# A change to a kernel

A Trainium2 kernel in Tile. Each change is traced through the code before it is run; then its result is given, and at the end why.

## The inputs

From the reference program:

~~~python
D_MODEL = 1024
BATCH = 1
SEQ = 2048
DEPTH = 1
CHUNK = 64
RWKV_HEADS = 16
RWKV_HEAD_DIM = 64
RWKV_WIDTH = RWKV_HEADS * RWKV_HEAD_DIM
DECAY_LORA = 64
ICLR_LORA = 64
S5_GROUPS = 32
S5_GROUP_DIM = 16
S5_WIDTH = S5_GROUPS * S5_GROUP_DIM
S5_STATE = 64
SHIFT_WIDTH = 3 * RWKV_WIDTH + DECAY_LORA + ICLR_LORA
IN_WIDTH = SHIFT_WIDTH + RWKV_WIDTH + 2 * S5_WIDTH + 2 * D_MODEL
SPLIT_POINTS = (SHIFT_WIDTH,
                SHIFT_WIDTH + RWKV_WIDTH,
                SHIFT_WIDTH + RWKV_WIDTH + S5_WIDTH,
                SHIFT_WIDTH + RWKV_WIDTH + 2 * S5_WIDTH,
                SHIFT_WIDTH + RWKV_WIDTH + 2 * S5_WIDTH + D_MODEL)
RWKV_SPLITS = (RWKV_WIDTH, 2 * RWKV_WIDTH, 3 * RWKV_WIDTH, 3 * RWKV_WIDTH + DECAY_LORA)
RMS_EPS = 1e-6
LNX_EPS = 64e-5
DT_MIN = 1e-3
DT_MAX = 1e-1
kernel_name = 'rwkv7_s5_gated_hybrid_block'
_first_inputs = setup_inputs
_narrow_inputs = setup_inputs
~~~

The reference program's inputs, by name, type and shape:

~~~text
x: float32 [1, 2048, 1024]
norm_g: float32 [1, 1024]
w_in: float32 [1, 1024, 7296]
mu_shift: float32 [1, 3200]
w0: float32 [1, 1024]
w_up: float32 [1, 64, 1024]
a0: float32 [1, 1024]
a_up: float32 [1, 64, 1024]
k_k: float32 [1, 1024]
k_a: float32 [1, 1024]
r_k: float32 [1, 16, 64]
lnx_g: float32 [1, 1024]
lnx_b: float32 [1, 1024]
lam_re: float32 [1, 32, 64]
lam_im: float32 [1, 32, 64]
log_dt: float32 [1, 32]
b_re: float32 [1, 32, 64, 16]
b_im: float32 [1, 32, 64, 16]
c_re: float32 [1, 32, 16, 64]
c_im: float32 [1, 32, 16, 64]
d_skip: float32 [1, 32, 16]
w_glu: float32 [1, 512, 1024]
b_glu: float32 [1, 1024]
p_a: float32 [1, 1024, 1024]
p_b: float32 [1, 512, 1024]
w_out: float32 [1, 1024, 1024]
final_g: float32 [1024]
~~~

## The kernel

This version passes the check below. Parts that the changes do not touch are left out, as marked.

~~~python
import math
from itertools import chain
from contextlib import ExitStack
import concourse.bass as bass
import concourse.tile as tile
from concourse import mybir
from concourse._compat import with_exitstack
from concourse.masks import make_identity
F32 = mybir.dt.float32
F32R = mybir.dt.float32r
AF = mybir.ActivationFunctionType
ALU = mybir.AluOpType
PSUM = bass.MemoryType.PSUM
DRAM = bass.MemoryType.DRAM
P = 128
T = 2048
D = 1024
NP = 8
TB = 512
NTB = T // TB
C = 64
NC = TB // C
G = 32
GB = 4
SC = 8
NCH = T // SC
EH = math.exp(-0.5)
MAGIC = 12582912.0
RATE = 6.9
SKIP = ()
SOLVE = 3
P1 = 13
P2 = 21
TAIL = 1.5
# ... lines 35 to 38 left out
    def __init__(self, eng):
        self.eng, self.chain, self.due = eng, iter(()), 0
    def step(self):
        if self.due and next(self.chain, 0) == 0:
            self.due = 0
        self.due = max(self.due - 1, 0)
    def catch_up(self, left=0):
        while self.due > left:
            self.step()
    def __getattr__(self, name):
        f = getattr(self.eng, name)
        def call(*a, **kw):
            r = f(*a, **kw)
            self.step()
            return r
        return call
# ... lines 55 to 86 left out
):
    nc = tc.nc
    pe, act, pool, sp = nc.tensor, nc.scalar, nc.gpsimd, nc.sync
# ... lines 90 to 94 left out
    const = ctx.enter_context(tc.tile_pool(name="const", bufs=1))
    wp = ctx.enter_context(tc.tile_pool(name="wp", bufs=2))
    psg = ctx.enter_context(tc.tile_pool(name="psg", bufs=2, space=PSUM))
    psm = ctx.enter_context(tc.tile_pool(name="psm", bufs=3, space=PSUM))
    dram = ctx.enter_context(tc.tile_pool(name="dram", bufs=1, space=DRAM))
    def dtile(name, shape):
        return dram.tile(shape, F32, tag=name, name=name)
# ... lines 102 to 109 left out
    def ctile(name, shape, dt=F32):
        return const.tile(shape, dt, tag=name, name=name)
    ident = ctile("ident", [P, P])
    make_identity(nc, ident)
    cen = ctile("cen", [P, P])
    ones = wp.tile([P, 4, P], F32, tag="raw", name="ones")[:, 0, :]
# ... lines 116 to 135 left out
    prows = wp.tile([P, 4, P], F32, tag="raw", name="prows")[0:101, 0, :]
# ... lines 137 to 141 left out
        sp.dma_start(out=prows[o:o + n, :], in_=s.rearrange("(n p) -> n p", p=P))
        o += n
    pps = psm.tile([P, 512], F32, tag="m", name="pps")
# ... lines 145 to 156 left out
    def mu(i):
        return prm[:, i:i + 1]
    def omm(i):
        return pd[:, i:i + 1]
    def col(base, i, tl=None):
        tl = prm if tl is None else tl
        return tl[:, base + i:base + i + 1]
    def dma_w(src, nk, name):
        raws = []
        for a in range(0, nk, 4):
            raw = wp.tile([P, 4, P], F32, tag="raw", name=f"raw_{name}_{a}")
            pool.dma_start(out=raw, in_=src[a * P:(a + 4) * P, :].rearrange("(k p) c -> p k c", p=P))
            raws.append(raw)
        return raws
    rest_ = []
    def split_later(hi, lo, src):
        act.copy(hi, src)
        rest_.append(lambda: dve.tensor_tensor(out=lo, in0=src, in1=hi.bitcast(F32), op=ALU.subtract))
    def split_w(raw, name, later=False):
        hi = wp.tile([P, 4, P], F32R, tag="whi", bufs=3, name=f"whi_{name}")
        lo = wp.tile([P, 4, P], F32R, tag="wlo", bufs=3, name=f"wlo_{name}")
        (split_later if later else split)(hi, lo, raw)
        return hi, lo
    def load_w(src, nk, name):
        return [split_w(raw, f"{name}_{i}") for i, raw in enumerate(dma_w(src, nk, name))]
    def gemm_g(ps, w, xs, nk, n=2):
        xhi, xlo = xs
        for k in range(nk):
            hi, lo = w[k // 4]
            pe.matmul(ps, hi[:, k % 4, :], xhi[:, k, :], start=(k == 0), stop=False)
            pe.matmul(ps, hi[:, k % 4, :], xlo[:, k, :], start=False, stop=False)
            pe.matmul(ps, lo[:, k % 4, :], xhi[:, k, :], start=False, stop=(k == nk - 1))
            if k % n == n - 1:
                yield 3 * n
    def gemm(ps, w, xs, nk):
        for _ in gemm_g(ps, w, xs, nk):
            pass
    def split(hi, lo, src, scale=None):
        if scale is None:
            act.copy(hi, src)
            dve.tensor_tensor(out=lo, in0=src, in1=hi.bitcast(F32), op=ALU.subtract)
        else:
            act.activation(out=hi, in_=src, func=AF.Copy, scale=scale)
            dve.scalar_tensor_tensor(out=lo, in0=src, scalar=scale, in1=hi.bitcast(F32), op0=ALU.mult, op1=ALU.subtract)
    phr = ctx.enter_context(ExitStack())
    hp = phr.enter_context(tc.tile_pool(name="hp", bufs=2, side="right"))
    zp = phr.enter_context(tc.tile_pool(name="zp", bufs=3, side="right"))
    gp = phr.enter_context(tc.tile_pool(name="gp", bufs=2, side="right"))
    ph1 = ExitStack()
    if True:
        one = ph1.enter_context(tc.tile_pool(name="one", bufs=1))
        phu = ExitStack()
        u1 = phu.enter_context(tc.tile_pool(name="u1", bufs=1, side="right"))
        sm = ph1.enter_context(tc.tile_pool(name="sm", bufs=3))
        pst = phu.enter_context(tc.tile_pool(name="pst", bufs=2, space=PSUM))
        pso = phu.enter_context(tc.tile_pool(name="pso", bufs=1, space=PSUM))
        drx = ph1.enter_context(tc.tile_pool(name="drx", bufs=2, space=DRAM))
        carry = one.tile([P, 25], F32, tag="carry", name="carry")
        pool.memset(carry, 0.0)
        phup = ExitStack()
        up = phup.enter_context(tc.tile_pool(name="up", bufs=2))
        ust = up.tile([P, NP, C], F32, tag="ust", bufs=1, name="ust")
        pool.memset(ust, 0.0)
        HS = (slice(0, 64), slice(64, 128))
        def drain(g):
            for _ in g:
                pass
        selr = one.tile([P, 32], F32, tag="selr", name="selr")
# ... lines 225 to 227 left out
        onec = one.tile([P, 1], F32, tag="onec", name="onec")
        pool.memset(onec, 1.0)
        def c3(t):
            return t.rearrange("p (c t) -> p c t", t=C)
        H, XW, XA, Z, GT, U = {}, {}, {}, {}, {}, {}
        def phase_a(tb, early):
            hhi = hp.tile([P, 8, TB], F32R, tag="hhi", name=f"hhi{tb}")
            hlo = hp.tile([P, 8, TB], F32R, tag="hlo", name=f"hlo{tb}")
            H[tb] = (hhi, hlo)
            def front(j, xs):
                t0 = tb * TB + j * P
                ss = sm.tile([P, 2], F32, tag="ss", name=f"ss_{tb}_{j}")
                for q in range(2):
                    if early:
                        xf = zp.tile([P, TB], F32, tag="rk"[q], name=f"x_{tb}_{j}_{q}")
                    else:
                        xf = gp.tile([P, TB], F32, tag="xh", name=f"x_{tb}_{j}_{q}")
# ... lines 245 to 247 left out
                for q in range(2):
                    junk = psm.tile([P, 512], F32, tag="m", name=f"junk_{tb}_{j}_{q}")
# ... lines 250 to 257 left out
            def back(j, xs):
                pss = []
                for q in range(2):
                    ps = psm.tile([P, 4, P], F32, tag="m", name=f"tps_{tb}_{j}_{q}")
                    for i in range(4):
                        pe.transpose(ps[:, i, :], xs[q][:, i * P:(i + 1) * P], ident)
                    pss.append(ps)
                    xv = xs[q].rearrange("p (k c) -> p k c", c=P)
                    dve.tensor_tensor(out=xv, in0=ps, in1=prm[:, 93 + 4 * q:97 + 4 * q].unsqueeze(2).to_broadcast([P, 4, P]), op=ALU.mult)
                for q in range(2):
                    split_later(hhi[:, 4 * q:4 * q + 4, j * P:(j + 1) * P], hlo[:, 4 * q:4 * q + 4, j * P:(j + 1) * P], xs[q].rearrange("p (k c) -> p k c", c=P))
# ... lines 269 to 285 left out
        def shift(ps, dst, ci):
            act.activation(out=dst, in_=ps, func=AF.Copy, scale=omm(ci))
            def rest():
                dve.scalar_tensor_tensor(out=dst[:, 1:TB], in0=ps[:, 0:TB - 1], scalar=mu(ci), in1=dst[:, 1:TB], op0=ALU.mult, op1=ALU.add)
                dve.scalar_tensor_tensor(out=dst[:, 0:1], in0=carry[:, ci:ci + 1], scalar=mu(ci), in1=dst[:, 0:1], op0=ALU.mult, op1=ALU.add)
                act.copy(carry[:, ci:ci + 1], ps[:, TB - 1:TB])
            rest_.append(rest)
        late = []
        YA, YL = set(), set()
        DONE = dict(r=0, v=0)
        units = [(p, tb) for half in range(2) for p in range(NP) for tb in (2 * half, 2 * half + 1)]
        NU = len(units)
        def flush():
            for _ in range(len(late)):
                late.pop(0)()
        def settle():
            for _ in range(len(rest_)):
                rest_.pop(0)()
        class Job:
            def __init__(self, src, tbs, name, fin):
                self.src, self.tbs, self.name, self.fin = src, tbs, name, fin
                self.raws, self.w, self.bg, self.end, self.pre, self.need = None, [], None, None, None, None
            def dma(self):
                if self.raws is None:
                    self.raws = dma_w(self.src, 8, self.name)
            def split(self, i):
                self.dma()
                while len(self.w) <= i:
                    self.w.append(split_w(self.raws[len(self.w)], f"{self.name}_{len(self.w)}", True))
            def run(self):
                pss = [psg.tile([P, TB], F32, tag="g", name=f"p{self.name}_{tb}") for tb in self.tbs]
# ... lines 317 to 341 left out
        LEFT = [0]
        def stream(js):
# ... lines 344 to 375 left out
            settle()
        def with_bg(js, g, gap, end=True):
            def spaced():
                for _ in g:
                    for _ in range(gap):
                        yield
            b = spaced()
            for j in js:
                j.bg = b
            if end:
                js[-1].end = b
            return js
        def lora(tbs):
            def fin(tb, ps):
                zl = gp.tile([P, TB], F32, tag="sq", name=f"zl{tb}")
                shift(ps, zl, 24)
                XW[tb] = hp.tile([P, TB], F32R, tag="xw", name=f"xw{tb}")
                XA[tb] = hp.tile([P, TB], F32R, tag="xa", name=f"xa{tb}")
                def more():
                    act.activation(out=zl[0:64], in_=zl[0:64], func=AF.Tanh)
                    act.copy(XA[tb][64:128], zl[64:128])
                    act.copy(XW[tb][0:64], zl[0:64])
                    def last():
                        dve.tensor_tensor(out=XA[tb][0:64], in0=zl[64:128], in1=XA[tb][64:128].bitcast(F32), op=ALU.subtract)
                        dve.tensor_tensor(out=XW[tb][64:128], in0=zl[0:64], in1=XW[tb][0:64].bitcast(F32), op=ALU.subtract)
                    rest_.append(last)
# ... lines 402 to 405 left out
        def rkv(p, tbs):
            jobs = []
            for i, key in enumerate(("r", "k", "v")):
                def fin(tb, ps, i=i, key=key):
                    dst = zp.tile([P, TB], F32, tag=key, bufs=4 if key == "v" else 3, name=f"z{key}{tb}_{p}")
                    shift(ps, dst, i * 8 + p)
                    rest_.append(lambda: Z.__setitem__((p, tb, key), dst))
                j = Job(w_in[:, i * D + p * P:i * D + (p + 1) * P], tbs, f"{key}{p}{tbs[0]}", fin)
                last = units.index((p, tbs[-1]))
                j.need = lambda key=key, last=last: last - (4 if key == "v" else 3) < DONE["v" if key == "v" else "r"]
                jobs.append(j)
            return jobs
        base = {"u": 4224, "ga": 3200, "gb": 4736, "ma": 5248, "mb": 6272}
        def extra(kind, i, tbs):
            c0 = base[kind] + i * P
            def fin(tb, ps):
                nm = f"{kind}{i}_{tb}"
                t = gp.tile([P, TB], F32, tag="sq", name="ex" + nm)
                if kind == "gb" or kind == "ga":
                    act.activation(out=t, in_=ps, func=AF.Tanh, scale=0.5)
                    def rest():
                        GA.add((kind, i, tb))
                        dve.scalar_tensor_tensor(out=t, in0=t, scalar=1.0, in1=ps, op0=ALU.add, op1=ALU.mult)
                        pool.dma_start(out=(gb_d if kind == "gb" else ga_d)[tb][i * P:(i + 1) * P, :], in_=t)
# ... lines 430 to 440 left out
        def load_ya(tb):
            hhi = hp.tile([P, 8, TB], F32R, tag="hhi", name=f"yhi{tb}")
            hlo = hp.tile([P, 8, TB], F32R, tag="hlo", name=f"ylo{tb}")
            H[NTB + tb] = (hhi, hlo)
            raws = []
            for k in range(9):
                while k < 8 and (k, tb) not in YA:
                    yield
                if k < 8:
                    raws.append(gp.tile([P, TB], F32, tag="xh", name=f"yraw{tb}_{k}"))
# ... lines 451 to 460 left out
        def stage_a(m, tbs):
            sgs = {}
            def pre():
                for tb in tbs:
                    sgs[tb] = gp.tile([P, TB], F32, tag="sq", name=f"sg{m}_{tb}")
                    sp.dma_start(out=sgs[tb], in_=sa_d[tb][m * P:(m + 1) * P, :])
            def fin(key, ps):
                tb = key - NTB
                dve.scalar_tensor_tensor(out=sgs[tb], in0=sgs[tb], scalar=1.0, in1=ps, op0=ALU.add, op1=ALU.mult)
                sp.dma_start(out=pa_d[tb][m * P:(m + 1) * P, :], in_=sgs[tb])
# ... lines 471 to 474 left out
        LW = {}
        GA = set()
        def lora_dma(p):
            lraw = wp.tile([P, 2, P], F32, tag="lraw", bufs=1, name=f"lraw_{p}_{len(LW)}")
            for i, src in enumerate((w_up, a_up)):
                for j in range(2):
                    sp.dma_start(out=lraw[64 * j:64 * j + 64, i, :], in_=src[0, :, p * P:(p + 1) * P])
            return lraw
        def lora_w(p, half, lraw):
            n = f"_{p}_{half}"
            lhi = wp.tile([P, 2, P], F32R, tag="lhi", bufs=1, name="lhi" + n)
            llo = wp.tile([P, P], F32R, tag="llo", bufs=1, name="llo" + n)
            act.copy(lhi, lraw)
            for j in range(2):
                dve.tensor_tensor(out=llo[HS[j]], in0=lraw[HS[j], j, :], in1=lhi[HS[j], j, :].bitcast(F32), op=ALU.subtract)
            LW[p, half] = (lhi, llo)
        def prep1(p, tb):
            n = f"_{p}_{tb}"
            r, k, v = Z[p, tb, "r"], Z[p, tb, "k"], Z.pop((p, tb, "v"))
            xw, xa = XW[tb], XA[tb]
            u = U[p, tb] = dict(v=v)
            lhi, llo = LW[p, tb // 2]
            psi = psm.tile([P, TB], F32, tag="m", name="psi" + n)
            pe.matmul(psi, lhi[:, 1, :], xa, start=True, stop=False)
            pe.matmul(psi, llo[64:128, :], xa[64:128, :], start=False, stop=True)
            th = u1.tile([P, TB], F32, tag="tha", name="tha" + n)
            act.activation(out=th, in_=psi, func=AF.Tanh, bias=col(33, p, pd), scale=0.5)
            psw = psm.tile([P, TB], F32, tag="m", name="psw" + n)
            pe.matmul(psw, lhi[:, 0, :], xw, start=True, stop=False)
            pe.matmul(psw, llo[0:64, :], xw[0:64, :], start=False, stop=True)
            g = u1.tile([P, TB], F32, tag="G", name="G" + n)
            act.activation(out=g, in_=psw, func=AF.Tanh, bias=col(25, p, pd), scale=0.5)
            yield
            act.activation(out=g, in_=g, func=AF.Copy, bias=-EH / 2, scale=-EH / 2)
            sq = gp.tile([P, TB], F32, tag="sq", name="sq" + n)
            kh = u1.tile([P, TB], F32, tag="kh", name="kh" + n)
            act.activation(out=kh, in_=th, func=AF.Identity, bias=col(49, p, pd), scale=col(41, p, pd))
            yield
            act.activation(out=sq, in_=k, func=AF.Square, scale=col(41, p))
            dve.tensor_tensor_scan(out=g, data0=smask.rearrange("p c t -> p (c t)"), data1=g, initial=0.0, op0=ALU.mult, op1=ALU.add)
            yield
            dve.scalar_tensor_tensor(out=th, in0=th, scalar=1.0, in1=k, op0=ALU.add, op1=ALU.mult)
            eg = u1.tile([P, TB], F32, tag="eG", name="eG" + n)
            act.activation(out=eg, in_=g, func=AF.Exp)
            en = g
            act.activation(out=en, in_=g, func=AF.Exp, scale=-1.0)
            yield
            pss = psm.tile([P, TB], F32, tag="m", name="pss" + n)
            for c in range(NC):
                for h in range(2):
                    pe.matmul(pss[HS[h], c:c + 1], sq[HS[h], c * C:(c + 1) * C], onec[HS[h], :], start=True, stop=True)
            dve.tensor_tensor(out=kh, in0=k, in1=kh, op=ALU.mult)
            dd = sm.tile([P, NC], F32, tag="dd", name="dd" + n)
            dve.tensor_scalar(out=dd, in0=pss[:, 0:NC], scalar1=1e-24, scalar2=None, op0=ALU.max)
            dve.reciprocal(dd, dd)
            yield
            bk = u1.tile([P, NC, 3, C], F32, tag="BK", name="BK" + n)
            dve.tensor_tensor(out=bk[:, :, 1, :], in0=c3(kh), in1=c3(en), op=ALU.mult)
            dve.scalar_tensor_tensor(out=kh, in0=r, scalar=col(57, p), in1=kh, op0=ALU.mult, op1=ALU.mult)
            yield
            dve.scalar_tensor_tensor(out=bk[:, :, 0, :], in0=c3(th), scalar=col(41, p, pd2), in1=c3(en), op0=ALU.mult, op1=ALU.mult)
            act.copy(bk[:, :, 2, :], bk[:, :, 0, :])
            yield
            dec = sm.tile([P, NC, 1], F32, tag="dec", name="dec" + n)
            dve.tensor_copy(dec, c3(eg)[:, :, C - 1:C])
            ar = up.tile([P, NC, 2 * C], F32, tag="AR", bufs=3, name="AR" + n)
            dve.scalar_tensor_tensor(out=ar[:, :, 1:C], in0=c3(k)[:, :, 1:C], scalar=col(49, p, pd2), in1=c3(eg)[:, :, 0:C - 1], op0=ALU.mult, op1=ALU.mult)
            dve.tensor_scalar(out=ar[:, :, 0:1], in0=c3(k)[:, :, 0:1], scalar1=col(49, p, pd2), scalar2=None, op0=ALU.mult)
            yield
            pool.tensor_tensor(out=ar[:, :, C:2 * C], in0=c3(r), in1=c3(eg), op=ALU.mult)
            u.update(rk=kh, dec=dec, dd=dd, bk=bk, ar=ar)
            DONE["r"] += 1
            yield
        def post1(p, tb):
            n = f"_{p}_{tb}"
            u = U[p, tb]
            po = u["po"]
            y = u1.tile([P, TB], F32, tag="y", name="y" + n)
            act.copy(y, po)
            u["y"] = y
        def post1b(p, tb):
            n = f"_{p}_{tb}"
            u = U[p, tb]
            sq = u1.tile([P, TB], F32, tag="ysq", name="ysq" + n)
            act.activation(out=sq, in_=u["y"], func=AF.Square)
            u["ysq"] = sq
            gt = GT[p, tb] = gp.tile([P, TB], F32, tag="gt", bufs=1, name="gt" + n)
            sp.dma_start(out=gt, in_=ga_d[tb][p * P:(p + 1) * P, :])
        def bcast2(dst, src):
            for h in range(2):
                sp.dma_start(out=dst[HS[h]], in_=src[h].partition_broadcast(64))
        def sums(a, b, i):
            ps = psm.tile([P, TB], F32, tag="m", name=f"sums{i}")
# ... lines 568 to 571 left out
            rows = u1.tile([P, TB], F32, tag="ysq", name=f"rows{i}")
            yield
            sd = drx.tile([4, TB], F32, tag="sd", name=f"sd{i}")
            sd2 = drx.tile([2, TB], F32, tag="sd2", name=f"sd2{i}")
# ... lines 576 to 581 left out
            if b:
                cmp_ = sm.tile([P, 8], F32, tag="cmp", name=f"cmp{i}")
                sp.dma_start(out=cmp_, in_=sd[0:2].rearrange("r (a b) -> (r a) b", b=8))
            if a:
                rkb = U[a]["rkb"] = u1.tile([P, TB], F32, tag="rkv", bufs=3, name=f"rkb{i}")
                bcast2(rkb, sd[2:4])
            yield
            if b:
# ... lines 590 to 592 left out
                rs = U[b]["rs"] = u1.tile([P, TB], F32, tag="ysq", name=f"rs{i}")
# ... lines 594 to 614 left out
        def prep2(p, tb):
# ... lines 616 to 618 left out
            at = up.tile([P, NC, 2, 2 * C], F32, tag="AT", name="AT" + n)
            ld = drx.tile([2, 2, NC, 32, 32], F32, tag="ld", name="ld" + n)
            for c2 in range(NC // 4):
                pas = [psm.tile([P, 4, 2 * C], F32, tag="m", name=f"A{n}_{c2}_{h}") for h in range(2)]
# ... lines 623 to 640 left out
            ix = u1.tile([P, 32, 32], F32, tag="IX", name="IX" + n)
# ... lines 642 to 644 left out
            bt = up.tile([P, NC, 2, C], F32, tag="BT", name="BT" + n)
            for h in range(2):
                pb = psm.tile([P, NC, C], F32, tag="m", name=f"pb{n}_{h}")
# ... lines 648 to 651 left out
            su = up.tile([P, NC, P], F32, tag="SU", name="SU" + n)
            u.update(su=su, at=at, bt=bt)
            pv = psm.tile([P, NC, C], F32, tag="m", name="pv" + n)
# ... lines 655 to 662 left out
            rf = u1.tile([P, 8, 32], F32, tag="RF", name="RF" + n)
            tm = u1.tile([P, 8, 32], F32, tag="TM", name="TM" + n)
# ... lines 665 to 668 left out
            def solve():
                for s in range(31):
                    na, nt = s // 4 + 1, 31 - s
                    raw_dve.tensor_tensor(
                        out=tm[:, 0:na, 0:nt], in0=rf[:, 0:na, s:s + 1].to_broadcast([P, na, nt]),
                        in1=ix[:, s:s + 1, s + 1:32].to_broadcast([P, na, nt]), op=ALU.mult)
                    yield
                    raw_dve.tensor_tensor(out=rf[:, 0:na, s + 1:32], in0=rf[:, 0:na, s + 1:32], in1=tm[:, 0:na, 0:nt], op=ALU.add)
                    yield
# ... lines 678 to 684 left out
            rd = drx.tile([2, 2, NC, 8, 4, 32], F32, tag="rd", name="rd" + n)
# ... lines 686 to 688 left out
            r64 = up.tile([P, NC, C], F32, tag="R64", name="R64" + n)
# ... lines 690 to 698 left out
            t11 = u1.tile([P, NC, 32], F32, tag="TM", name="T11" + n)
            zt = u1.tile([P, NC, 32], F32, tag="RF", name="ZT" + n)
# ... lines 701 to 703 left out
            pz = psm.tile([P, TB], F32, tag="m", name="pz" + n)
# ... lines 705 to 714 left out
            pr = psm.tile([P, TB], F32, tag="m", name="pr" + n)
# ... lines 716 to 723 left out
        def scan(p, tb):
# ... lines 725 to 727 left out
            po = u["po"] = pso.tile([P, TB], F32, tag="o", name="po" + n)
            for c in range(NC):
                dec = decs[:, c, :]
                cur = su[:, c, :]
                px = pst.tile([P, 512], F32, tag="st", name=f"px{n}_{c}")
                for h in range(2):
                    pe.matmul(px[HS[h], 0:C], at[:, c, h, 0:C], cur[:, HS[h]], start=True, stop=True)
                rh = sm.tile([P, C], F32, tag="rh", name=f"rh{n}_{c}")
                dve.tensor_copy(rh, px[:, 0:C])
                us = sm.tile([P, C], F32, tag="us", name=f"us{n}_{c}")
# ... lines 738 to 743 left out
                pu = pst.tile([P, 512], F32, tag="st", name=f"pu{n}_{c}")
# ... lines 745 to 749 left out
                pn = pst.tile([P, 512], F32, tag="st", name=f"pn{n}_{c}")
# ... lines 751 to 763 left out
        MU, AD, SU = ALU.mult, ALU.add, ALU.subtract
        S5 = {}
        def tt(o_, a, b, op):
            dve.tensor_tensor(out=o_, in0=a, in1=b, op=op)
        def ts(o_, a, s1, op0, s2=None, op1=None):
            if op1 is None:
                dve.tensor_scalar(out=o_, in0=a, scalar1=s1, scalar2=None, op0=op0)
            else:
                dve.tensor_scalar(out=o_, in0=a, scalar1=s1, scalar2=s2, op0=op0, op1=op1)
        def s5_setup():
            pages = {}
            def st(name, shape=None, tag=None):
                shape = shape or [P, G]
                n = math.prod(shape[1:])
                key = tag or "r"
                pg = pages.get(key)
                if pg is None or pg[1] + n > TB:
                    pg = pages[key] = [zp.tile([P, TB], F32, tag=key, bufs=4 if key == "v" else 3, name="s5_" + name), 0]
                t_ = pg[0][:, pg[1]:pg[1] + n]
                pg[1] += n
                if len(shape) == 2:
                    return t_
                return t_.rearrange("p (a b) -> p a b", b=shape[2]) if len(shape) == 3 else t_.rearrange("p (a b c) -> p a b c", b=shape[2], c=shape[3])
            lam = u1.tile([G, 2, 2, C], F32, tag="kh", name="lamrows")
# ... lines 788 to 792 left out
            x1 = u1.tile([P, G, 16], F32, tag="tha", name="x1")
            x2 = u1.tile([P, G, 16], F32, tag="G", name="x2")
            tb3 = u1.tile([P, G, 16], F32, tag="eG", name="tb3")
# ... lines 796 to 798 left out
            for i, s in enumerate((c_re, c_im)):
                cr = st(f"cl{i}", [P, 4, C], "k")
                sp.dma_start(out=cr, in_=s[0].rearrange("(a g) h p -> (g h) a p", a=4))
                crs.append(cr)
            kz = st("kz", [P, 7 * 16])
            pool.memset(kz, 0.0)
            kd = S5["kd"] = dram.tile([G, 16, 15, 16], F32, tag="kd", name="kd")
            for a in range(4):
                sp.dma_start(out=kd[8 * a:8 * a + 8, :, 0:7, :].rearrange("g h t k -> (g h) (t k)"), in_=kz)
            dcol = st("dcol")
            pool.memset(dcol, 0.0)
            sp.dma_start(out=dcol.rearrange("(h s) g -> s h g", s=SC)[0], in_=d_skip[0].rearrange("g h -> h g"))
            hsel = st("hsel", [P, 16])
            pool.memset(hsel, 1.0)
            pool.affine_select(out=hsel, in_=hsel, pattern=[[-SC, 16]], compare_op=ALU.is_equal, fill=0.0, base=0, channel_multiplier=1)
            yield
            yield
            yield
            lr, li = st("lr"), st("li")
            for i, t_ in enumerate((lr, li)):
                ps = psm.tile([P, 512], F32, tag="m", name=f"lamps{i}")
# ... lines 820 to 862 left out
            def cmul(dr, di, ar_, ai_, br_, bi_, tmp):
                tt(dr, ar_, br_, MU)
                tt(tmp, ai_, bi_, MU)
                tt(dr, dr, tmp, SU)
                tt(di, ar_, bi_, MU)
                tt(tmp, ai_, br_, MU)
                tt(di, di, tmp, AD)
            plr = S5["plr"] = st("plr", [P, 9, G])
            pli = S5["pli"] = st("pli", [P, 9, G], "k")
            pool.memset(plr[:, 0, :], 1.0)
            pool.memset(pli[:, 0, :], 0.0)
            tt(plr[:, 1, :], mag, ur, MU)
            tt(pli[:, 1, :], mag, ui, MU)
            ct1 = st("ct1", [P, 4, G])
            yield
            for m in (1, 2, 4):
                br_ = plr[:, m:m + 1, :].to_broadcast([P, m, G])
                bi_ = pli[:, m:m + 1, :].to_broadcast([P, m, G])
                cmul(plr[:, m + 1:2 * m + 1], pli[:, m + 1:2 * m + 1], plr[:, 1:m + 1], pli[:, 1:m + 1], br_, bi_, ct1[:, 0:m])
                yield
            rho = S5["rho"] = st("rho")
            tt(rho, mag, mag, MU)
            for _ in range(2):
                tt(rho, rho, rho, MU)
            yield
            HG = G // 2
# ... lines 889 to 895 left out
            def unit(r, i):
                tt(f1, r, r, MU)
                tt(f2, i, i, MU)
                tt(f1, f1, f2, AD)
                ts(f1, f1, -0.5, MU, 1.5, AD)
                tt(r, r, f1, MU)
                tt(i, i, f1, MU)
            e9 = S5["e9"] = st("e9", [P, 9, 2, HG], "k")
            p4 = S5["p4"] = st("p4", [P, 5, 2, HG], "k")
            pool.memset(e9[:, 0, 0, :], 1.0)
            pool.memset(e9[:, 0, 1, :], 0.0)
            unit(er, ei)
            yield
            cur, oth = (er, ei), (gr, gi)
            for q in range(3):
                if q == 2:
                    oth = (e9[:, 1, 0], e9[:, 1, 1])
                cmul(*oth, *cur, *cur, f1)
                unit(*oth)
                cur, oth = oth, cur
                yield
            for m in (1, 2, 4):
                br_ = e9[:, m:m + 1, 0].to_broadcast([P, m, HG])
                bi_ = e9[:, m:m + 1, 1].to_broadcast([P, m, HG])
                cmul(e9[:, m + 1:2 * m + 1, 0], e9[:, m + 1:2 * m + 1, 1], e9[:, 1:m + 1, 0], e9[:, 1:m + 1, 1], br_, bi_, ct1[:, 0:m, 0:HG])
                unit(e9[:, 2 * m, 0], e9[:, 2 * m, 1])
                yield
            dve.tensor_copy(p4[:, 0], e9[:, 8])
            for q in range(4):
                c_ = (p4[:, q, 0], p4[:, q, 1])
                n_ = (p4[:, q + 1, 0], p4[:, q + 1, 1])
                cmul(*n_, *c_, *c_, f1)
                unit(*n_)
                yield
# ... lines 930 to 948 left out
            for i, cr in enumerate(crs):
                for a in range(4):
                    ps = psm.tile([P, 512], F32, tag="m", name=f"cps{i}_{a}")
# ... lines 952 to 963 left out
            bst2 = S5["bst2"] = st("bst2", [P, G, 16], "v")
            def bc(f):
                return f.unsqueeze(2).to_broadcast([P, G, 16])
            tt(bst1, x1, bc(fr), MU)
# ... lines 968 to 971 left out
            yield
            tt(tb3, x1, bc(fi), MU)
            tt(bst2, bst2, tb3, SU)
            yield
            dsel = S5["dsel"] = st("dsel", [P, G, 16], "v")
            tt(dsel, hsel.unsqueeze(1).to_broadcast([P, G, 16]), bc(dcol), MU)
            yield
        def s5_run(gm):
            ph2 = ExitStack()
            s1 = ph2.enter_context(tc.tile_pool(name="s5c", bufs=1))
            sa = ph2.enter_context(tc.tile_pool(name="s5a", bufs=2))
            sb = None
            kd, plr, pli, rho, e9, p4 = (S5[k] for k in ("kd", "plr", "pli", "rho", "e9", "p4"))
            cst1, cst2, bst1, bst2, dsel = (S5[k] for k in ("cst1", "cst2", "bst1", "bst2", "dsel"))
            NB = G // GB
            CE, CW, TB_ = {}, {}, {}
            pps_ = [s1.tile([P, NCH + 1], F32, tag=f"pp{i}", name=f"pp{i}") for i in range(2)]
            for t_ in pps_:
                dve.memset(t_[:, 0:1], 0.0)
            def tables_e(B):
                cw = s1.tile([P, 2, GB, NCH + 1], F32, tag="cw", name=f"cw{B}")
# ... lines 993 to 997 left out
                while m < NCH:
# ... lines 999 to 1002 left out
                    tmp = s1.tile([P, 2, GB, NCH // 2], F32, tag="cwt", name=f"cwt{B}_{m}")
# ... lines 1004 to 1014 left out
            def spread(b):
                ce = CE[b] = sb.tile([P, 2, GB, NCH + 1], F32, tag="ce", name=f"ce{b}")
                for j in range(2):
                    sp.dma_start(out=ce[HS[j]], in_=CW[b // 2][HS[b % 2]])
            TM_ = {}
            def tables_m(b):
# ... lines 1021 to 1023 left out
                def pw(t_, lo_):
                    return t_[:, lo_:lo_ + SC, gs].rearrange("p s g -> p g s").unsqueeze(2).to_broadcast(shp)
                def cf(t_):
                    return t_[:, gs, :].unsqueeze(3).to_broadcast(shp)
                def comb(dst, lo_, c_a, c_b):
                    tmp = s1.tile(shp, F32, tag="tmp", name=f"tmp{n}_{lo_}")
                    tt(dst, pw(plr, lo_), cf(c_a), MU)
                    yield
                    tt(tmp, pw(pli, lo_), cf(c_b), MU)
                    yield
                    tt(dst, dst, tmp, AD)
                    yield
                ur_ = sa.tile([P, GB, NCH], F32, tag="uR", name="uR" + n)
                r0 = 64 * (b % 2)
                sp.dma_start(out=ur_, in_=us_d[b // 2][r0:r0 + 64].rearrange("(g h) s c -> (h s) g c", h=16))
                i1 = s1.tile(shp, F32, tag="i1", name="i1" + n)
                yield from comb(i1, 0, bst1, bst2)
                yield
                kps = psm.tile([P, GB, 16], F32, tag="m", name="kps" + n)
                for g in range(GB):
                    pe.matmul(kps[:, g, :], i1[:, g].rearrange("p h s -> p (h s)"), cst1[:, GB * b + g, :], start=True, stop=True)
                ps = psm.tile([P, GB, P], F32, tag="m", name="mps" + n)
                for g in range(GB):
                    pe.transpose(ps[:, g, :], i1[:, g].rearrange("p h s -> p (h s)"), ident)
                yield
                m1 = sa.tile([P, GB, P], F32, tag="m1", name="m1" + n)
                m2 = sa.tile([P, GB, P], F32, tag="m2", name="m2" + n)
                act.copy(m1, ps)
                act.copy(m2[:, :, 0:64], ps[:, :, 64:128])
                act.activation(out=m2[:, :, 64:128], in_=ps[:, :, 0:64], func=AF.Copy, scale=-1.0)
                ks = s1.tile([P, GB, 16], F32, tag="ks", name="ks" + n)
                tt(ks, kps, dsel[:, gs, :], AD)
                for g in range(GB):
                    sp.dma_start(out=kd[GB * b + g, :, 7:15, :].rearrange("h s k -> h s k"), in_=ks[:, g, :])
                TM_[b] = (m1, m2, ur_)
                yield
                o1 = sb.tile(shp, F32, tag="o1", name="o1" + n)
                o2 = sb.tile(shp, F32, tag="o2", name="o2" + n)
                yield from comb(o1, 1, cst1, cst2)
                tg = s1.tile([P, GB, P], F32, tag="tg", name="tg" + n)
                for s in range(SC):
                    sp.dma_start(
                        out=tg.rearrange("(h s) g x -> s h g x", s=SC)[s],
                        in_=kd[gs, :, s:s + SC, :].rearrange("g h t k -> h g (t k)"))
                yield
                act.copy(o2[0:64], o1[64:128])
                act.activation(out=o2[64:128], in_=o1[0:64], func=AF.Copy, scale=-1.0)
                yield
                yield
                yield
                yield
                tk = sb.tile(shp, F32, tag="tk", name="tk" + n)
                act.copy(tk.rearrange("p g k t -> p g t k"), tg.rearrange("p g (t k) -> p g t k", k=16))
                TB_[b] = (o1, o2, tk, ur_)
                yield
            PX, PX2, PY = {}, {}, {}
            def head(j):
                b, g = divmod(j, GB)
                m1, m2, ur_ = TM_[b]
                px = PX[j] = psm.tile([P, 2, NCH], F32, tag="m", name=f"px{j}")
                pe.matmul(px[:, 0, :], m1[:, g, :], ur_[:, g, :], start=True, stop=True)
                pe.matmul(px[:, 1, :], m2[:, g, :], ur_[:, g, :], start=True, stop=True)
            def middle(j):
# ... lines 1087 to 1090 left out
                xa_ = sb.tile([P, NCH], F32, tag="xa", name=f"xa{j}")
                xb_ = sb.tile([P, NCH], F32, tag="xb", name=f"xb{j}")
# ... lines 1093 to 1101 left out
                ya_ = sb.tile([P, NCH], F32, tag="ya", name=f"ya{j}")
                yb_ = sb.tile([P, NCH], F32, tag="yb", name=f"yb{j}")
# ... lines 1104 to 1107 left out
            YO = {}
            def tail(j):
                b, g = divmod(j, GB)
                o1, o2, tk, ur_ = TB_[b]
                if j % 2 == 0:
                    PY[j // 2] = psy.tile([P, 2, NCH], F32, tag="y", name=f"py{j}")
                py = PY[j // 2][:, j % 2, :]
                ya_, yb_ = PX2.pop(j)
                pe.matmul(py, tk[:, g].rearrange("p k t -> p (k t)"), ur_[:, g, :], start=True, stop=False)
                pe.matmul(py, o1[:, g].rearrange("p k t -> p (k t)"), ya_, start=False, stop=False)
                pe.matmul(py, o2[:, g].rearrange("p k t -> p (k t)"), yb_, start=False, stop=True)
            def gelu(j):
                b, g = divmod(2 * j, GB)
                if g == 0:
                    YO[b] = s1.tile([P, GB, NCH], F32, tag="yo", name=f"yo{b}")
                act.activation(out=YO[b][:, g:g + 2], in_=PY.pop(j), func=AF.Gelu_apprx_tanh)
                if g + 2 == GB:
                    r0 = 64 * (b % 2)
                    sp.dma_start(out=ys_d[b // 2][r0:r0 + 64].rearrange("(g h) s c -> (h s) g c", h=16), in_=YO.pop(b))
            def until(g_, done, b):
                while b not in done:
                    next(g_)
# ... lines 1130 to 1140 left out
            sb = phr.enter_context(tc.tile_pool(name="s5b", bufs=2, side="right"))
            psy = ph2.enter_context(tc.tile_pool(name="psy", bufs=3, space=PSUM))
# ... lines 1143 to 1188 left out
        NU = len(units)
# ... lines 1190 to 1200 left out
        def take(n, tbs):
            return [extra(*next(it), tbs) for _ in range(n)]
# ... lines 1203 to 1223 left out
        with tc.manual_schedule():
# ... lines 1225 to 1235 left out
            for n in range(-1, NU + 1):
# ... lines 1237 to 1243 left out
                if n == NU - 2:
                    setup = s5_setup()
                last = n == NU
                if last:
                    drain(setup)
                    phup.close()
                    s5 = s5_run(gm)
                for slot in range(11 if last else 24):
                    if slot == 0 and b:
                        post1(*b)
                    next(sc, None)
                    if slot == 1 and b:
                        while ("ga", *b) not in GA:
                            next(gm)
                        post1b(*b)
# ... lines 1259 to 1270 left out
                    if slot == P1 and a:
                        while (*a, "v") not in Z:
                            next(gm)
                        p1 = prep1(*a)
                    next(p1, None)
                    if slot >= (8 if last else P2):
                        next(q2, None)
                    dve.catch_up(2)
                    if (n, slot) >= (NU - 2, 4):
                        next(setup, None)
                        if slot % 3 == 0:
                            next(setup, None)
                    if last:
                        next(s5, None)
                    credit += TAIL if n >= NU - 1 else rate
                    while credit >= 1:
                        if next(gm, None):
                            break
                        credit -= 1
# ... lines 1290 to 1293 left out
            while not next(s5):
                pass
            phu.close()
            drain(s5)
            ph1.close()
    phr.close()
    with ExitStack() as ph3:
        wo = ph3.enter_context(tc.tile_pool(name="wo", bufs=1))
        e2 = ph3.enter_context(tc.tile_pool(name="e2", bufs=2))
        e1 = ph3.enter_context(tc.tile_pool(name="e1", bufs=1))
        pso = ph3.enter_context(tc.tile_pool(name="psout", bufs=1, space=PSUM))
        fgb = wo.tile([P, D], F32, tag="fgb", name="fgb")
        sp.dma_start(out=fgb, in_=final_g.partition_broadcast(P))
        whi = wo.tile([P, 8, D], F32R, tag="wohi", name="wohi")
        wlo = wo.tile([P, 8, D], F32R, tag="wolo", name="wolo")
        for k in range(8):
            raw = e2.tile([P, 8, P], F32, tag="xres", name=f"woraw{k}")
# ... lines 1311 to 1313 left out
        for tb in range(NTB):
            hi = e1.tile([P, 4, TB], F32R, tag="yshi", name=f"yshi{tb}")
            lo = e1.tile([P, 4, TB], F32R, tag="yslo", name=f"yslo{tb}")
            for k in range(4):
                raw = e2.tile([P, TB], F32, tag="sgb", name=f"ysraw{tb}_{k}")
                sp.dma_start(out=raw.rearrange("p (s c) -> p s c", s=SC), in_=ys_d[k][:, :, tb * 64:(tb + 1) * 64])
                split(hi[:, k, :].rearrange("p (c s) -> p c s", s=SC), lo[:, k, :].rearrange("p (c s) -> p c s", s=SC), raw.rearrange("p (s c) -> p c s", s=SC))
            gb = e1.tile([P, 4, TB], F32, tag="gbl", name=f"gbl{tb}")
            sp.dma_start(out=gb, in_=gb_d[tb].rearrange("(k p) t -> p k t", p=P))
            bhi = e1.tile([P, 4, TB], F32R, tag="ybhi", name=f"ybhi{tb}")
            blo = e1.tile([P, 4, TB], F32R, tag="yblo", name=f"yblo{tb}")
            for m in range(4):
                w = load_w(w_glu[:, 512 + m * P:512 + (m + 1) * P], 4, f"glu2{m}_{tb}")
                ps = psg.tile([P, TB], F32, tag="g", name=f"pg2{m}_{tb}")
                gemm(ps, w, (hi, lo), 4)
                th = e2.tile([P, TB], F32, tag="gth", name=f"g2th{m}_{tb}")
# ... lines 1330 to 1332 left out
                ps = psg.tile([P, TB], F32, tag="g", name=f"pg1{m}_{tb}")
# ... lines 1334 to 1336 left out
            mhi = e1.tile([P, 8, TB], F32R, tag="mhi", name=f"mhi{tb}")
            mlo = e1.tile([P, 8, TB], F32R, tag="mlo", name=f"mlo{tb}")
            for m in range(8):
                w = load_w(p_b[:, m * P:(m + 1) * P], 4, f"pb{m}_{tb}")
                ps = psg.tile([P, TB], F32, tag="g", name=f"ppb{m}_{tb}")
                gemm(ps, w, (bhi, blo), 4)
                sg = e2.tile([P, TB], F32, tag="sgb", name=f"sgb{m}_{tb}")
                sp.dma_start(out=sg, in_=sb_d[tb][m * P:(m + 1) * P, :])
                pa = e2.tile([P, TB], F32, tag="pal", name=f"pal{m}_{tb}")
# ... lines 1346 to 1349 left out
            for j in range(TB // P):
                t0 = tb * TB + j * P
                js = slice(j * P, (j + 1) * P)
                xt = e2.tile([P, D], F32, tag="xres", name=f"xres{tb}_{j}")
                sp.dma_start(out=xt, in_=x[t0:t0 + P, :])
                for q in range(2):
                    ps = pso.tile([P, TB], F32, tag=f"out{q}", name=f"pout{tb}_{j}_{q}")
# ... lines 1357 to 1362 left out
                sq = e2.tile([P, D], F32, tag="osq", name=f"osq{tb}_{j}")
                ss = e2.tile([P, 1], F32, tag="oss", name=f"oss{tb}_{j}")
# ... lines 1365 to 1369 left out
_INS = ['x', 'norm_g', 'w_in', 'mu_shift', 'w0', 'w_up', 'a0', 'a_up', 'k_k', 'k_a', 'r_k', 'lnx_g', 'lnx_b',
        'lam_re', 'lam_im', 'log_dt', 'b_re', 'b_im', 'c_re', 'c_im', 'd_skip', 'w_glu', 'b_glu', 'p_a', 'p_b',
        'w_out', 'final_g']
_OUTS = [((1, 2048, 1024), 'float32')]
def kernel(**inputs):
# ... lines 1375 to 1381 left out
    for name in _INS:
        a = _np.ascontiguousarray(inputs[name])
        arrays[f"in_{name}_dram"] = a
        args.append(nc.dram_tensor(f"in_{name}_dram", a.shape, _mybir.dt.from_np(a.dtype), kind="ExternalInput").ap())
    for i, (shape, dtype) in enumerate(_OUTS):
        dt = _mybir.dt.from_np(_np.dtype(dtype))
        args.append(nc.dram_tensor(f"out_{i}_dram", shape, dt, kind="ExternalOutput").ap())
# ... lines 1389 to 1394 left out
~~~

## The check

Each version is built for the chip and then run in the instruction-level simulator with its race detector on. The run must end, and the outputs must be finite and agree with the reference within bounds. A version can fail by a data race, a semaphore race, a deadlock, NaN or inf, wrong values, a read of memory that it has not written, or a refusal by the build. The simulator fills memory that was never written with NaN and refuses most reads of bytes that still belong to an earlier tile. Tile gives a tile its slot at its first write; tiles of one tag take their slots in the order in which the code first writes them, while other ready work may be reordered; a deadlock over slots is found when the kernel is built. The race detector takes semaphore waits and drains, with what follows from them, as order. Queue order serves between TensorE's matmuls and transposes, except in the row-tile case below; on another engine it does not order a compute instruction's write after an earlier compute instruction's read, whatever the distance. It also counts as data races, when nothing orders them, two engines on one PSUM bank and 32-partition quadrant, reads included; two matmuls from different row tiles of one tiling mode into one bank and quadrant; and two Pool instructions in which different Q7 cores both read or both write the same 16 partitions, the cores being counted from each operand's start partition. A wait on an engine's compute instruction covers its earlier compute instructions. Most reads of SBUF or PSUM bytes last written under another tensor's name are refused, padding included.

## Change 1, to the kernel above

~~~diff
--- before.py
+++ after.py
@@ -800,17 +800,9 @@
                 cr = st(f"cl{i}", [P, 4, C], "k")
                 sp.dma_start(out=cr, in_=s[0].rearrange("(a g) h p -> (g h) a p", a=4))
                 crs.append(cr)
-            kz = st("kz", [P, 7 * 16])
-            pool.memset(kz, 0.0)
-            kd = S5["kd"] = dram.tile([G, 16, 15, 16], F32, tag="kd", name="kd")
-            for a in range(4):
-                sp.dma_start(out=kd[8 * a:8 * a + 8, :, 0:7, :].rearrange("g h t k -> (g h) (t k)"), in_=kz)
             dcol = st("dcol")
             pool.memset(dcol, 0.0)
             sp.dma_start(out=dcol.rearrange("(h s) g -> s h g", s=SC)[0], in_=d_skip[0].rearrange("g h -> h g"))
-            hsel = st("hsel", [P, 16])
-            pool.memset(hsel, 1.0)
-            pool.affine_select(out=hsel, in_=hsel, pattern=[[-SC, 16]], compare_op=ALU.is_equal, fill=0.0, base=0, channel_multiplier=1)
             yield
             yield
             yield
@@ -863,10 +855,12 @@
             def cmul(dr, di, ar_, ai_, br_, bi_, tmp):
                 tt(dr, ar_, br_, MU)
                 tt(tmp, ai_, bi_, MU)
+                tt(di, ar_, bi_, MU)
                 tt(dr, dr, tmp, SU)
-                tt(di, ar_, bi_, MU)
+                yield
                 tt(tmp, ai_, br_, MU)
                 tt(di, di, tmp, AD)
+                yield
             plr = S5["plr"] = st("plr", [P, 9, G])
             pli = S5["pli"] = st("pli", [P, 9, G], "k")
             pool.memset(plr[:, 0, :], 1.0)
@@ -878,8 +872,7 @@
             for m in (1, 2, 4):
                 br_ = plr[:, m:m + 1, :].to_broadcast([P, m, G])
                 bi_ = pli[:, m:m + 1, :].to_broadcast([P, m, G])
-                cmul(plr[:, m + 1:2 * m + 1], pli[:, m + 1:2 * m + 1], plr[:, 1:m + 1], pli[:, 1:m + 1], br_, bi_, ct1[:, 0:m])
-                yield
+                yield from cmul(plr[:, m + 1:2 * m + 1], pli[:, m + 1:2 * m + 1], plr[:, 1:m + 1], pli[:, 1:m + 1], br_, bi_, ct1[:, 0:m])
             rho = S5["rho"] = st("rho")
             tt(rho, mag, mag, MU)
             for _ in range(2):
@@ -897,36 +890,35 @@
                 tt(f1, r, r, MU)
                 tt(f2, i, i, MU)
                 tt(f1, f1, f2, AD)
+                yield
                 ts(f1, f1, -0.5, MU, 1.5, AD)
                 tt(r, r, f1, MU)
                 tt(i, i, f1, MU)
+                yield
             e9 = S5["e9"] = st("e9", [P, 9, 2, HG], "k")
             p4 = S5["p4"] = st("p4", [P, 5, 2, HG], "k")
             pool.memset(e9[:, 0, 0, :], 1.0)
             pool.memset(e9[:, 0, 1, :], 0.0)
-            unit(er, ei)
-            yield
+            yield from unit(er, ei)
             cur, oth = (er, ei), (gr, gi)
             for q in range(3):
                 if q == 2:
                     oth = (e9[:, 1, 0], e9[:, 1, 1])
-                cmul(*oth, *cur, *cur, f1)
-                unit(*oth)
+                yield from cmul(*oth, *cur, *cur, f1)
+                yield from unit(*oth)
                 cur, oth = oth, cur
                 yield
             for m in (1, 2, 4):
                 br_ = e9[:, m:m + 1, 0].to_broadcast([P, m, HG])
                 bi_ = e9[:, m:m + 1, 1].to_broadcast([P, m, HG])
-                cmul(e9[:, m + 1:2 * m + 1, 0], e9[:, m + 1:2 * m + 1, 1], e9[:, 1:m + 1, 0], e9[:, 1:m + 1, 1], br_, bi_, ct1[:, 0:m, 0:HG])
-                unit(e9[:, 2 * m, 0], e9[:, 2 * m, 1])
-                yield
+                yield from cmul(e9[:, m + 1:2 * m + 1, 0], e9[:, m + 1:2 * m + 1, 1], e9[:, 1:m + 1, 0], e9[:, 1:m + 1, 1], br_, bi_, ct1[:, 0:m, 0:HG])
+                yield from unit(e9[:, 2 * m, 0], e9[:, 2 * m, 1])
             dve.tensor_copy(p4[:, 0], e9[:, 8])
             for q in range(4):
                 c_ = (p4[:, q, 0], p4[:, q, 1])
                 n_ = (p4[:, q + 1, 0], p4[:, q + 1, 1])
-                cmul(*n_, *c_, *c_, f1)
-                unit(*n_)
-                yield
+                yield from cmul(*n_, *c_, *c_, f1)
+                yield from unit(*n_)
             fr, fi, den = ur, ui, dt
             tt(den, lr, lr, MU)
             tt(t1, li, li, MU)
@@ -974,16 +966,20 @@
             tt(bst2, bst2, tb3, SU)
             yield
             dsel = S5["dsel"] = st("dsel", [P, G, 16], "v")
-            tt(dsel, hsel.unsqueeze(1).to_broadcast([P, G, 16]), bc(dcol), MU)
+            tt(dsel, ident.rearrange("p (h s) -> p s h", s=SC)[:, 0].unsqueeze(1).to_broadcast([P, G, 16]), bc(dcol), MU)
             yield
         def s5_run(gm):
             ph2 = ExitStack()
             s1 = ph2.enter_context(tc.tile_pool(name="s5c", bufs=1))
             sa = ph2.enter_context(tc.tile_pool(name="s5a", bufs=2))
             sb = None
-            kd, plr, pli, rho, e9, p4 = (S5[k] for k in ("kd", "plr", "pli", "rho", "e9", "p4"))
+            plr, pli, rho, e9, p4 = (S5[k] for k in ("plr", "pli", "rho", "e9", "p4"))
             cst1, cst2, bst1, bst2, dsel = (S5[k] for k in ("cst1", "cst2", "bst1", "bst2", "dsel"))
             NB = G // GB
+            sel = s1.tile([P, SC, P], F32, tag="sel", name="sel")
+            pool.memset(sel, 0.0)
+            for t in range(SC):
+                pool.tensor_copy(sel[:, t, :].rearrange("p (h s) -> p h s", s=SC)[:, :, SC - 1 - t:SC], ident.rearrange("p (h s) -> p h s", s=SC)[:, :, 0:t + 1])
             CE, CW, TB_ = {}, {}, {}
             pps_ = [s1.tile([P, NCH + 1], F32, tag=f"pp{i}", name=f"pp{i}") for i in range(2)]
             for t_ in pps_:
@@ -1039,6 +1035,7 @@
                 i1 = s1.tile(shp, F32, tag="i1", name="i1" + n)
                 yield from comb(i1, 0, bst1, bst2)
                 yield
+                yield
                 kps = psm.tile([P, GB, 16], F32, tag="m", name="kps" + n)
                 for g in range(GB):
                     pe.matmul(kps[:, g, :], i1[:, g].rearrange("p h s -> p (h s)"), cst1[:, GB * b + g, :], start=True, stop=True)
@@ -1053,27 +1050,20 @@
                 act.activation(out=m2[:, :, 64:128], in_=ps[:, :, 0:64], func=AF.Copy, scale=-1.0)
                 ks = s1.tile([P, GB, 16], F32, tag="ks", name="ks" + n)
                 tt(ks, kps, dsel[:, gs, :], AD)
-                for g in range(GB):
-                    sp.dma_start(out=kd[GB * b + g, :, 7:15, :].rearrange("h s k -> h s k"), in_=ks[:, g, :])
                 TM_[b] = (m1, m2, ur_)
                 yield
                 o1 = sb.tile(shp, F32, tag="o1", name="o1" + n)
                 o2 = sb.tile(shp, F32, tag="o2", name="o2" + n)
                 yield from comb(o1, 1, cst1, cst2)
-                tg = s1.tile([P, GB, P], F32, tag="tg", name="tg" + n)
-                for s in range(SC):
-                    sp.dma_start(
-                        out=tg.rearrange("(h s) g x -> s h g x", s=SC)[s],
-                        in_=kd[gs, :, s:s + SC, :].rearrange("g h t k -> h g (t k)"))
+                tps = psm.tile([P, SC, GB, 16], F32, tag="m", name="tps" + n)
+                for t in range(SC):
+                    pe.matmul(tps[:, t], sel[:, t, :], ks, start=True, stop=True)
                 yield
                 act.copy(o2[0:64], o1[64:128])
                 act.activation(out=o2[64:128], in_=o1[0:64], func=AF.Copy, scale=-1.0)
                 yield
-                yield
-                yield
-                yield
                 tk = sb.tile(shp, F32, tag="tk", name="tk" + n)
-                act.copy(tk.rearrange("p g k t -> p g t k"), tg.rearrange("p g (t k) -> p g t k", k=16))
+                act.copy(tk.rearrange("p g k t -> p t g k"), tps)
                 TB_[b] = (o1, o2, tk, ur_)
                 yield
             PX, PX2, PY = {}, {}, {}
@@ -1247,8 +1237,8 @@
                 if last:
                     drain(setup)
                     phup.close()
-                    s5 = s5_run(gm)
-                for slot in range(11 if last else 24):
+                    s5, ready = s5_run(gm), None
+                for slot in range(13 if last else 24):
                     if slot == 0 and b:
                         post1(*b)
                     next(sc, None)
@@ -1273,15 +1263,14 @@
                             next(gm)
                         p1 = prep1(*a)
                     next(p1, None)
-                    if slot >= (8 if last else P2):
+                    if slot >= (10 if last else P2):
                         next(q2, None)
                     dve.catch_up(2)
                     if (n, slot) >= (NU - 2, 4):
-                        next(setup, None)
-                        if slot % 3 == 0:
+                        for _ in range(n - NU + 3):
                             next(setup, None)
-                    if last:
-                        next(s5, None)
+                    if last and not ready:
+                        ready = next(s5)
                     credit += TAIL if n >= NU - 1 else rate
                     while credit >= 1:
                         if next(gm, None):
@@ -1291,8 +1280,8 @@
                 drain(p2)
                 drain(p1)
                 drain(q2)
-            while not next(s5):
-                pass
+            while not ready:
+                ready = next(s5)
             phu.close()
             drain(s5)
             ph1.close()
~~~

### Trace

1. Hunks in order.
   - `s5_setup` loses `kz`, the DRAM tile `kd` and its four zero DMAs, and `hsel`.
   - `cmul` issues `tt(di, ar_, bi_, MU)` earlier and becomes a generator of two yields. Its callers use `yield from`.
   - `unit` becomes a generator of two yields.
   - `dsel` reads a strided view of `ident`.
   - `s5_run` drops `kd` and builds `sel` [128, 8, 128] in pool `s5c` on Pool.
   - `tables_m` gains one yield before `kps`, loses the `kd` stores and `tg`, gains `tps` in PSUM tag "m" with eight matmuls, loses three yields, and copies `tk` from PSUM.
   - The driver keeps `ready`, runs 13 last slots instead of 11, starts `q2` at 10, and steps `setup` 1, 2 or 3 times per slot.

2. Does dropping `kz` (112 columns) and `hsel` (16) from tag "r" upset the paging? `st` opens a page when `pg[1] + n > TB`, which is next-fit. Lines 820 to 862 are left out, so the page positions cannot be listed. Removing items from a next-fit sequence leaves (page, level) no later at every following item. The "r" page count therefore cannot rise above what three slots already held. Tags "k" and "v" are unchanged.

3. `cmul` order. `dr` = ar·br, `tmp` = ai·bi, `di` = ar·bi, `dr -= tmp`, then `tmp` = ai·br, `di += tmp`. The early `di` write now comes before `dr -= tmp`, so it would matter if `di` overlapped `dr` or `tmp`; `di` aliasing an input read later would be wrong in either order. In the q loop `cur` is (er, ei) and `oth` is (gr, gi), then swapped; at q=2 `oth` is e9[:,1]. With m=1 the output is rows 2:3 and the inputs are row 1; with m=4, rows 5:9 against 1:5. In the p4 loop, row q+1 against row q. None overlap, and `tmp` is rewritten only after the subtraction.

4. A generator called without `yield from` would do nothing. Every printed call of `cmul` and `unit` is converted. Lines 930 to 948 are left out and cannot be judged. `s5_run` cannot reach these local names. `f1`, `f2` and `ct1` belong to setup alone, so suspending between steps lets no other writer in.

5. Could the new stepping bring a page's first write ahead of a reader that must release the slot? Added yields: plr loop 3, first `unit` 1, q loop 12, e9 loop 9, p4 loop 12, together 37. Calls before the last iteration: old 20 + 7 + 24 + 8 = 59, new 20 + 48 = 68. In iteration NU-2 the new rate is the lower one; new calls overtake old only about ten slots into NU-1, at call 41 or so, where the added yields already put the work behind. The lead at the end is 9 against 37 added. So setup's later writes, `dsel` among them, come no earlier than before, and `drain(setup)` still finishes setup before `phup.close()`.

6. `dsel`. Old `hsel[p, h]` kept 1 where p - 8h = 0. The view `"p (h s) -> p s h"` at s=0 is ident[p, 8h], which is 1 only at p = 8h. The shape is [128, 16], broadcast to [128, 32, 16]. `ident` was written by `make_identity`. This is identical.

7. `sel` against `kd`. Old: `kd[g,h,7+s,k]` = ks[(h s), g, k], and tg[(h s), g, t, k] = kd[g,h,s+t,k], so 0 when s+t < 7, else ks row (h, s+t-7). New: column (h, 7-t+j) of `sel[:, t]` takes ident column (h, j) for j = 0..t.
   - t=0: only column s=7, from row s=0.
   - t=3: columns 4..7 from rows 0..3.
   - t=7: all columns, the identity.
   
   With s = 7-t+j the source row is j = s+t-7. The matmul computes lhsT.T @ rhs, so row (h s) of `tps[:, t]` is ks row (h, s+t-7), or 0. The match is exact.

8. `sel` is written by `pool.memset` and eight `pool.tensor_copy`. Both operands are in SBUF and fp32, which suits GpSimd. All start at partition 0, so each Q7 core handles the same 16 partitions in each instruction, and the cross-core hazard does not arise. Memset covers all bytes. The memset-to-copy and copy-to-matmul dependencies are on tiles, so Tile's semaphores order them.

9. Space. `s5c` gains 4096 and loses 2048 bytes per partition. Printed s5c tiles: cw 8224, cwt 4096, pp 2056, tmp 2048, i1 2048, ks 256, yo 4096, sel 4096 = 26920. s5a: 2·(4096 + 2048 + 2048) = 16384. The sum is 43304. The closed `up` pool held ust 2048, AR 12288, AT 16384, BT 8192, SU 8192, R64 4096 = 51200. The printed tiles fit in what was released, about 7.7 KiB to spare; padding is small.

10. PSUM `tps`: 8·4·16 = 512 fp32 = 2048 bytes, one bank. Each matmul has N = 64 and `start=True`. As the Trainium skill's PSUM page states, `first_mm` clears bits over the bank, not data, so earlier t columns survive; no group accumulates across another. All eight are full-height K=128 matmuls, so no two row tiles meet.

11. Could tag "m" (three slots) deadlock? `tps` is held from its matmuls through two yields to `act.copy(tk...)`. `head` also draws from "m". The driver at 1143 to 1188 is left out. With roughly 13 yields of `tables_m` per block of four heads, about one head would fall in that window, short of the three later allocations needed to want the slot of `tps` back. This stays the residual uncertainty.

12. The `tk` copy: ACT reads PSUM [p, t, g, k] and writes `"p g k t -> p t g k"`, three free dims beside the partition, fp32, into SBUF. ScalarE may read PSUM. Shapes are 8, 4, 16 on both sides, and the element map equals the old one. `ks` has one slot; the next block's `tt(ks, ...)` waits for PE through Tile.

13. Yields. Before `sb` opens, the extra yield only delays `TM_[b]`, so `sb.tile` is not reached sooner. `until` loops on membership in a dict, not on a count. Fewer yields afterwards fill `TB_` earlier.

14. Driver. `ready = next(s5)` stops stepping once true, and `while not ready` completes it before `phu.close()`. A readiness reached inside the slots is no longer lost. `q2` gets slots 10, 11, 12, three steps as with 8, 9, 10, then `drain(q2)`. Exhausted `setup` returns None.

15. Weighing: values are equal by steps 3, 6 and 7, space by step 9, banks by step 10. The riskiest new access is `tps` in tag "m" across yields; its copy two yields on, `act.copy(tk.rearrange("p g k t -> p t g k"), tps)`, frees it. No printed line leads to a failure, so a pass is expected.

Verdict before the run: it passes the check (chance of passing: 83 in 100).

### Result

The version passed the check.

## Why change 1 passed

A near version deadlocked:

~~~text
DeadlockException: Deadlock detected!
Tile s5_cst1_25570 (needed by I-25574, InstTensorCopy from kernel.py::951) is waiting for a slot of tag 'r' of pool 'zp' (bufs=3); all of that tag's slots are held by s5_ct1_24860, s5_dt_24128, s5_t2_24230.
Tile cps0_3_25584 (needed by I-25585, InstMatmult from kernel.py::947) is waiting for a slot of tag 'm' of pool 'psm' (bufs=3); all of that tag's slots are held by cps0_0_25572, cps0_1_25576, cps0_2_25580.
Tile raw_pa1_2_0_25658 (needed by I-25659, InstDMACopy from kernel.py::168) is waiting for a slot of tag 'raw' of pool 'wp' (bufs=2); all of that tag's slots are held by raw_pa0_2_0_25464, raw_pa0_2_4_25466.
[cut]
~~~

From that version to this one:

~~~diff
--- before.py
+++ after.py
@@ -804,7 +804,4 @@
             pool.memset(dcol, 0.0)
             sp.dma_start(out=dcol.rearrange("(h s) g -> s h g", s=SC)[0], in_=d_skip[0].rearrange("g h -> h g"))
-            band = S5["band"] = st("band", [P, 16, 15])
-            pool.memset(band, 0.0)
-            pool.tensor_copy(band[:, :, 7:15], ident.rearrange("p (h s) -> p h s", s=SC))
             yield
             yield
@@ -970,5 +967,5 @@
             yield
             dsel = S5["dsel"] = st("dsel", [P, G, 16], "v")
-            tt(dsel, band[:, :, 7].unsqueeze(1).to_broadcast([P, G, 16]), bc(dcol), MU)
+            tt(dsel, ident.rearrange("p (h s) -> p s h", s=SC)[:, 0].unsqueeze(1).to_broadcast([P, G, 16]), bc(dcol), MU)
             yield
         def s5_run(gm):
@@ -977,10 +974,11 @@
             sa = ph2.enter_context(tc.tile_pool(name="s5a", bufs=2))
             sb = None
-            band, plr, pli, rho, e9, p4 = (S5[k] for k in ("band", "plr", "pli", "rho", "e9", "p4"))
+            plr, pli, rho, e9, p4 = (S5[k] for k in ("plr", "pli", "rho", "e9", "p4"))
             cst1, cst2, bst1, bst2, dsel = (S5[k] for k in ("cst1", "cst2", "bst1", "bst2", "dsel"))
             NB = G // GB
             sel = s1.tile([P, SC, P], F32, tag="sel", name="sel")
+            pool.memset(sel, 0.0)
             for t in range(SC):
-                act.copy(sel[:, t, :].rearrange("p (h s) -> p h s", s=SC), band[:, :, t:t + SC])
+                pool.tensor_copy(sel[:, t, :].rearrange("p (h s) -> p h s", s=SC)[:, :, SC - 1 - t:SC], ident.rearrange("p (h s) -> p h s", s=SC)[:, :, 0:t + 1])
             CE, CW, TB_ = {}, {}, {}
             pps_ = [s1.tile([P, NCH + 1], F32, tag=f"pp{i}", name=f"pp{i}") for i in range(2)]
~~~

The easiest place to break is tag `'r'` of pool `zp`: three slots, one `[P, TB]` page of 512 columns each, shared by every default `st(...)`. A new page opens when `pg[1] + n > TB`.

Change 1 only removes columns there: `kz` 112 and `hsel` 16. The delay matrices go to their own `sel` tile in `s5c`, built from `ident`. `dsel` reads `ident` too.

The near version removed the same 128 columns but added `band = S5["band"] = st("band", [P, 16, 15])`, 240 columns, net 112 more. Its message shows `s5_cst1` waiting for a fourth page while pages named `s5_ct1`, `s5_dt` and `s5_t2` hold all three slots. Likely `band` pushed `t2` off the first page, which then pushed `ct1` off the second; the full list of items is not printed.

Those pages cannot be released first. After `cst1` in the code, setup still reads `dcol` (for `dsel`), `tables_m` still reads `plr`, the item drawn just before `ct1` opened its page, and `s5_run` still takes `rho`, drawn right after `ct1`. In the near version `s5_run` also reads `band`. The `psm` and `raw` waits in the message are likely consequences.

The deciding rule comes from the message and the code: a tile gets a slot only when one is free, and a page stays held until its last reader. With `band` gone, `cst1` gets its slot.

On a chip. No chip run of this version is shown, and a pass in the simulator leaves that open.

The trace in hindsight. The forecast was right. Step 2 decided it: removing items from a next-fit sequence cannot move later items to a later page. It took the three-slot count from the passing kernel and did not follow page lifetimes; the result settles that doubt.

Step 5 is false in "old 20 + 7 + 24 + 8 = 59". Slots 4 to 23 hold six multiples of 3 (6, 9, 12, 15, 18, 21), so the old count is 20 + 6 + 24 + 8 = 58. "The lead at the end is 9" should be 10. The 37 added yields recount correctly, so the conclusion stands.

Step 11 guessed head spacing from the unprinted driver; the pass settles that the build finds no deadlock over tag "m". Steps 2, 4 and 9 also leaned on left-out lines.

To carry over. When a scratch tensor is added to or taken from a paged allocator with few slots, recount the columns per page and check whether a later full-page item needs one more page while every earlier page still has a later reader.
